# A change to a kernel

A Trainium2 kernel in raw Bass. Each change is traced through the code before it is run; then its result is given, and at the end why.

## The inputs

From the reference program:

~~~python
D_MODEL = 1024
BATCH = 1
SEQ = 2048
DEPTH = 1
DEC_BATCH = 1
DEC_SEQ = 64
PAST_LEN = 128
CHUNK = 64
HEAD_DIM = 64
MIX_WIDTH = D_MODEL
EPS = 1e-6
SCALE = HEAD_DIM ** -0.5
NEG = -1e30
A_HEADS = 8
A_LEFT_CHUNKS = 8
A_BAND = A_LEFT_CHUNKS + 1
A_CTX = A_LEFT_CHUNKS * CHUNK
MAX_REL = 128
A_WIDTH = A_HEADS * HEAD_DIM
B_HEADS = 8
B_KV_HEADS = 2
B_GROUP = B_HEADS // B_KV_HEADS
WINDOW = 128
B_LEFT_CHUNKS = WINDOW // CHUNK
B_BAND = B_LEFT_CHUNKS + 1
B_CTX = WINDOW
B_WIDTH = B_HEADS * HEAD_DIM
B_KV_WIDTH = B_KV_HEADS * HEAD_DIM
ROPE_THETA = 10000.0
IN_COLS = 3 * A_WIDTH + B_WIDTH + 2 * B_KV_WIDTH
IN_SPLITS = [A_WIDTH, 2 * A_WIDTH, 3 * A_WIDTH, 3 * A_WIDTH + B_WIDTH, 3 * A_WIDTH + B_WIDTH + B_KV_WIDTH]
D_FF = 2816
CONV_W = 3
kernel_name = "hybrid_chunkband_swa_sink_convffn_step"
_drawn_inputs = setup_inputs
def setup_inputs(seed: int = 0) -> dict:
    key = jax.random.key(seed)
    ks = jax.random.split(key, 21)
    def nrm(k, shape, scale=1.0):
        return scale * jax.random.normal(k, shape, jnp.float32)
    a_len = min(A_CTX, PAST_LEN)
    b_len = min(B_CTX, PAST_LEN)
    return {
        "x_prompt": nrm(ks[0], (BATCH, SEQ, D_MODEL)),
        "x_sample": nrm(ks[1], (DEC_BATCH, DEC_SEQ, D_MODEL)),
        "cache_a_k": nrm(ks[2], (DEPTH, DEC_BATCH, a_len, A_HEADS, HEAD_DIM)),
        "cache_a_v": nrm(ks[3], (DEPTH, DEC_BATCH, a_len, A_HEADS, HEAD_DIM)),
        "cache_b_k": nrm(ks[4], (DEPTH, DEC_BATCH, b_len, B_KV_HEADS, HEAD_DIM)),
        "cache_b_v": nrm(ks[5], (DEPTH, DEC_BATCH, b_len, B_KV_HEADS, HEAD_DIM)),
        "state_conv": nrm(ks[6], (DEPTH, DEC_BATCH, CONV_W - 1, D_FF)),
        "norm_attn": 1.0 + nrm(ks[7], (DEPTH, D_MODEL), 0.05),
        "w_in": nrm(ks[8], (DEPTH, D_MODEL, IN_COLS), D_MODEL ** -0.5),
        "q_norm_a": 1.0 + nrm(ks[9], (DEPTH, HEAD_DIM), 0.05),
        "k_norm_a": 1.0 + nrm(ks[10], (DEPTH, HEAD_DIM), 0.05),
        "rel_bias_a": nrm(ks[11], (DEPTH, A_HEADS, 2 * MAX_REL + 1), 0.1),
        "q_norm_b": 1.0 + nrm(ks[12], (DEPTH, HEAD_DIM), 0.05),
        "k_norm_b": 1.0 + nrm(ks[13], (DEPTH, HEAD_DIM), 0.05),
        "sinks_b": nrm(ks[14], (DEPTH, B_HEADS), 0.5),
        "w_out": nrm(ks[15], (DEPTH, MIX_WIDTH, D_MODEL), MIX_WIDTH ** -0.5),
        "norm_ffn": 1.0 + nrm(ks[16], (DEPTH, D_MODEL), 0.05),
        "w_gate_up": nrm(ks[17], (DEPTH, D_MODEL, 2 * D_FF), D_MODEL ** -0.5),
        "conv_w": nrm(ks[18], (DEPTH, CONV_W, D_FF), CONV_W ** -0.5),
        "conv_b": nrm(ks[19], (DEPTH, D_FF), 0.01),
        "w_down": nrm(ks[20], (DEPTH, D_FF, D_MODEL), D_FF ** -0.5),
    }
def setup_inputs(seed=0):
    import zlib
    import numpy as np
    out = dict(_drawn_inputs(seed))
    spreads = {}
    factors = {'q_norm_a': 8.0, 'rel_bias_a': 6.605, 'q_norm_b': 8.0, 'sinks_b': 64.0, 'conv_b': 8.0}
    for name, (base, spread) in spreads.items():
        noise = np.random.default_rng([zlib.crc32(name.encode()), seed]).standard_normal(out[name].shape)
        drawn = base * np.exp(spread * noise) if base else spread * noise
        out[name] = __import__('jax').numpy.asarray(drawn.astype(out[name].dtype))
    for name, factor in factors.items():
        out[name] = (out[name] * factor).astype(out[name].dtype)
    return out
~~~

## The kernel

This version passes the check below. Parts that the changes do not touch are left out, as marked.

~~~python
from contextlib import ExitStack
import concourse.bass as bass
from concourse import mybir
from concourse.alu_op_type import AluOpType as ALU
F32 = mybir.dt.float32
F32R = mybir.dt.float32r
BF16 = mybir.dt.bfloat16
ACT = mybir.ActivationFunctionType
AX = mybir.AxisListType
P = 128
D_MODEL = 1024
SEQ = 2048
DEC = 64
PAST = 128
TOKENS = SEQ + DEC
# ... lines 16 to 18 left out
HEADS = 8
# ... lines 20 to 24 left out
KD = D_MODEL // P
N_BLOCKS = 3
BLOCK = TOKENS // N_BLOCKS
KF = D_FF // P
SUBS = 2
SUB = BLOCK // SUBS
PASSES = ((0, 0), (0, 1), (1, 0))
ds = bass.ds
class Memory:
    def __init__(self, nc, ctx, stage, barrier=True):
        self.nc, self.ctx, self.stage, self.barrier, self.sems = nc, ctx, stage, barrier, []
        ctx.callback(self.clear)
    def clear(self):
        self.nc.clear_and_free_semaphores(self.sems)
        if self.barrier:
            self.nc.all_engine_barrier()
    def sbuf(self, name, shape, dtype=F32):
        return self.ctx.enter_context(self.nc.sbuf_tensor(f"{self.stage}_{name}", shape, dtype))
    def psum(self, name, shape, dtype=F32):
        return self.ctx.enter_context(self.nc.psum_tensor(f"{self.stage}_{name}", shape, dtype))
    def sem(self, name):
        self.sems.append(self.nc.alloc_semaphore(f"{self.stage}_{name}"))
        return self.sems[-1]
# ... lines 48 to 56 left out
PART_SIZES = (2, 4, 4, 4, 4, 4)
# ... lines 58 to 61 left out
class WeightSums:
    def __init__(self, m, pieces, w_quads, t_gu, t_dn, parts=None):
        self.nc, self.first, self.count = m.nc, pieces[0], pieces[1] - pieces[0]
        self.w_quads, self.t_gu, self.t_dn, self.list = w_quads, t_gu, t_dn, weight_pieces()
        self.parts = parts or [m.sbuf(f"quads{i}", [P, 2, 4, P], F32R) for i in range(3)]
        self.ld, self.st = ([m.sem(f"{n}{i}") for i in range(3)] for n in ("quads_ld", "w_st"))
        self.sum_ok, self.hi_ok, self.lo_ok = (m.sem(n) for n in ("wsum_ok", "whi_ok", "wlo_ok"))
    def load(self, n):
        at = n - self.first
        if at >= self.count:
            return
        if at > 2:
            self.nc.gpsimd.wait_ge(self.st[at % 3], 16 * (at // 3))
        self.nc.gpsimd.dma_start(self.parts[at % 3][:, 1].bitcast(F32), self.w_quads[n]).then_inc(self.ld[at % 3], 16)
# ... lines 76 to 104 left out
class Passed:
    def __init__(self, nc, ctx, w_quads, t_gu, t_dn):
        m = Memory(nc, ctx, "passed")
        self.prep = WeightSums(m, (PREPARED[0][0], PREPARED[1][1]), w_quads, t_gu, t_dn)
        with ExitStack() as before:
            self.last_operands = [before.enter_context(nc.sbuf_tensor(f"project_h1_{part}", [P, KD, P], F32R))[:] for part in ("hi", "lo")]
        self.raw = m.sbuf("raw", [P, HEADS + HEADS + 2, P])
        self.bias = m.sbuf("bias", [P, HEADS, 2 * P])
        self.far = m.sbuf("far", [P, HEADS, 2])
        self.ident = m.sbuf("ident", [P, P])
        self.raw0_ld, self.bias_ld, self.bias_sub, self.bias_set, self.last_st = (
            m.sem(n) for n in ("raw0_ld", "bias_ld", "bias_sub", "bias_set", "last_st"))
# ... lines 117 to 119 left out
def load_raw(eng, raw, q_a, k_a, qk_b, c, w, sem):
    by_heads = "f (a p) n -> p (f a) n"
    twice(eng, raw[:, 0:HEADS, 0:w], q_a[:, :, c:c + w].rearrange(by_heads, p=HEAD), sem)
    twice(eng, raw[:, HEADS:2 * HEADS, 0:w], k_a[:, :, c:c + w].rearrange(by_heads, p=HEAD), sem)
    twice(eng, raw[:, 2 * HEADS:, 0:w], qk_b[HEADS // 2:, :, c:c + w].rearrange(by_heads, p=HEAD), sem)
def project(nc, passed, x_tiles, x_rows, w_in, gains, gains_rope, rope_rows, ident, rel, q_a, k_a, qk_b, v_all, rel_rows):
    TILES = TOKENS // P + 1
# ... lines 127 to 129 left out
    COLS = 2304
    KP = 2
    PIECES = [(c, k) for c in range(NC) for k in range(0, KD, KP)]
    HA, HB = 16, 10
    with ExitStack() as ctx:
# ... lines 135 to 142 left out
        with ExitStack() as before:
            w_raw = before.enter_context(nc.sbuf_tensor("project_w_raw", [P, KD, COLS], F32))[:]
# ... lines 145 to 152 left out
        g_in = m.sbuf("g_in", [P, KD + 2])
# ... lines 154 to 170 left out
        const_ld, rope_ld, x_ld, xt_ld, cs_ld, rel_st = (
            m.sem(n) for n in ("const_ld", "rope_ld", "x_ld", "xt_ld", "cs_ld", "rel_st"))
        w_ld = [m.sem(f"w_ld{i}") for i in range(len(PIECES))]
        w_hi_ok, w_lo_ok = m.sem("w_hi_ok"), m.sem("w_lo_ok")
# ... lines 175 to 188 left out
        def _(sp):
            def load_x(t):
# ... lines 191 to 193 left out
                sp.dma_start(x_raw[:, :, 0:w], x_tiles[t, :, :, 0:w]).then_inc(x_ld, 16)
# ... lines 195 to 204 left out
            def load_w(n):
                c, k = PIECES[n]
                first, width = CHUNKS[c]
                sp.dma_start(raw_piece(n), w_in[:, KD * first + k * width:KD * first + (k + KP) * width].rearrange("p (a n) -> p a n", a=KP))\
                    .then_inc(w_ld[n], 16)
            def store_b(t):
                c0, w = place(t)
                sp.wait_ge(cpb_ok, 2 * (t + 1))
                sp.dma_start(qk_b[:, :, c0:c0 + w].rearrange("k p n -> p k n"), ot_b[:, :, 0:w])\
                    .then_inc(st_b if t + 1 < TILES else passed.last_st, 16)
            def store_a(t):
                c0, w = place(t)
                sp.wait_ge(cpa_ok, 2 * t + 1)
                sp.dma_start(q_a[:, :, c0:c0 + w].rearrange("k p n -> p k n"), ot_a[:, 0:4, 0:w])\
                    .then_inc(st_a if t + 1 < TILES else passed.last_st, 16)
                sp.wait_ge(cpa_ok, 2 * t + 2)
                sp.dma_start(k_a[:, :, c0:c0 + w].rearrange("k p n -> p k n"), ot_a[:, 4:8, 0:w])\
                    .then_inc(st_a if t + 1 < TILES else passed.last_st, 16)
            def store_v(t):
# ... lines 224 to 226 left out
                sp.dma_start(v_all[c0:c0 + w, :], v_sb[0:w, :])\
                    .then_inc(st_v if t + 1 < TILES else passed.last_st, 16)
            def load_attention():
# ... lines 230 to 233 left out
                sp.dma_start(passed.bias[:], bass.AP(rel_rows.tensor, P - 1, [[row - 1, P], [rel_rows.shape[2], HEADS], [1, 2 * P]]))\
                    .then_inc(passed.bias_ld, 16)
                sp.dma_start(passed.far[:], rel_rows[:, :, 0:2]).then_inc(passed.bias_ld, 16)
# ... lines 237 to 272 left out
        def _(pe):
            def chunk(t, c):
# ... lines 275 to 283 left out
                for k in range(KD):
                    if t == 0:
                        pe.wait_ge(w_lo_ok, c * KD + k + 1)
# ... lines 287 to 309 left out
            for t in range(TILES):
                chunk(t, QB)
                if t == 1:
                    pe.wait_ge(const_ld, 2 * 16)
# ... lines 314 to 326 left out
        def _(act):
# ... lines 328 to 340 left out
            def split_h(t):
                w = place(t)[1]
                act.wait_ge(x_ld, 16 * (t + 1))
# ... lines 344 to 346 left out
            def split_w(n):
                c, k = PIECES[n]
                first, width = CHUNKS[c]
                act.wait_ge(w_ld[n], 16)
                for i in range(KP):
                    nc.scalar.activation(w_hi[:, k + i, first:first + width], raw_piece(n)[:, i, :], ACT.Copy,
                                         scale=g_in[:, k + i:k + i + 1]).then_inc(w_hi_ok, 1)
# ... lines 354 to 367 left out
            def values(t, c, first, width, at):
                w = place(t)[1]
                if c == KV:
# ... lines 371 to 373 left out
                    else:
                        act.wait_ge(w_lo_ok, KP * len(PIECES))
# ... lines 376 to 394 left out
            nc.scalar.dma_start(g_in[:], gains).then_inc(const_ld, 16)
            nc.scalar.dma_start(ident_sb[:], ident).then_inc(const_ld, 16)
# ... lines 397 to 399 left out
            act.wait_ge(const_ld, 2 * 16)
# ... lines 401 to 435 left out
        def _(dve):
# ... lines 437 to 440 left out
            def low_w(n):
                c, k = PIECES[n]
                first, width = CHUNKS[c]
                for i in range(KP):
                    dve.wait_ge(w_hi_ok, KP * n + i + 1)
                    nc.vector.scalar_tensor_tensor(w_lo[:, k + i, first:first + width], raw_piece(n)[:, i, :],
                                                   g_in[:, k + i:k + i + 1],
                                                   w_hi[:, k + i, first:first + width].bitcast(F32), ALU.mult, ALU.subtract)\
                        .then_inc(w_lo_ok, 1)
# ... lines 450 to 547 left out
            dve.wait_ge(const_ld, 2 * 16)
            nc.vector.tensor_scalar(g_q[:], g_in[:, KD:KD + 1], SCALE, None, ALU.mult).then_inc(gains_ok, 1)
# ... lines 550 to 573 left out
            bias, far = passed.bias, passed.far
            dve.wait_ge(passed.bias_ld, 2 * 16)
            for h in range(HEADS):
                nc.vector.tensor_scalar(bias[:, h, :], bias[:, h, :], far[:, h, 0:1], None, ALU.subtract)\
                    .then_inc(passed.bias_sub, 1)
            dve.wait_ge(passed.bias_sub, HEADS)
            nc.vector.memset(bias[0:CHUNK, :, 2 * P - CHUNK:], NEG).then_inc(passed.bias_set, 1)
        @block.gpsimd
        def _(pool):
            pool.wait_ge(w_lo_ok, KP * len(PIECES))
# ... lines 584 to 590 stand in the diff
    FULL = 5
    NEAR = 2 * P
    HALF = FULL * P // 2
    KV_A, KV_B = HEADS, 2
    NKEY = KV_A + KV_B
    PAIRS_A, PAIRS_B = 4, 4
    T_BUFS = 6
    V_FEATURES = PAIRS_A * P + P
# ... lines 599 to 601 left out
    with ExitStack() as ctx:
        m = Memory(nc, ctx, "attend", barrier=False)
        v = m.sbuf("v", [P, TILES, V_FEATURES])
        keys = m.sbuf("keys", [P, NKEY, SEQ], F32R)
        raw, bias, ident_sb = passed.raw, passed.bias, passed.ident
        cache = m.sbuf("cache", [P, NKEY, P])
        raw_b = m.sbuf("raw_b", [P, HEADS, P])
        prep = passed.prep
# ... lines 610 to 628 left out
        ld, ld_b, const_ld, cache_ld = m.sem("ld"), m.sem("ld_b"), m.sem("const_ld"), m.sem("cache_ld")
# ... lines 630 to 633 left out
        s_ok, biased, max_ok, exp_ok, t_ok, t_act, t_dve, pv_ok, rden_ok, o_ok = (
            m.sem(n) for n in ("s_ok", "biased", "max_ok", "exp_ok", "t_ok", "t_act", "t_dve", "pv_ok", "rden_ok", "o_ok"))
        r_ok = m.sem("r_ok")
        o_st = [m.sem(f"o_st_{x}") for x in "ab"]
        def window(n, mixer):
            if n == TILES:
                return CACHE * P, 2 * P
            w = min(n + 1, FULL if mixer == "a" else 2)
            return (n + 1 - w) * P, w * P
        def first_tile(n, mixer):
            return window(n, mixer)[0] // P
# ... lines 645 to 648 left out
        def before(n, u, by=1):
# ... lines 650 to 654 left out
        def group_at(n, u, by=4):
            n, u = before(n, u, by)
# ... lines 657 to 661 left out
        def groups_before(n, u):
            return GROUPS * n + group_of(u)
# ... lines 664 to 682 left out
        block = ctx.enter_context(nc.Block())
        @block.sync
        def _(sp):
            by_heads = "f (a p) n -> p (f a) n"
            def load(n):
                c, w = place(n)
                load_raw(sp, raw, q_a, k_a, qk_b, c, w, ld)
                sp.dma_start(v[0:w, own_tile(n), :], v_all[c:c + w, :]).then_inc(ld, 16)
            def load_cache():
                twice(sp, cache[:, 0:KV_A, :], ka_cache.rearrange(by_heads, p=HEAD), cache_ld)
                twice(sp, cache[:, KV_A:, :], kb_cache.rearrange("(a p) n -> p a n", p=HEAD), cache_ld)
                sp.wait_ge(pv_ok, GROUPS * (FULL + 1))
                sp.dma_start(v[:, CACHE, 0:PAIRS_A * P], va_cache).then_inc(cache_ld, 16)
                sp.dma_start(v[:, CACHE, PAIRS_A * P:], vb_cache).then_inc(cache_ld, 16)
            def load_b(n):
                c, w = place(n)
                twice(sp, raw_b[:, :, 0:w], qk_b[0:PAIRS_B, :, c:c + w].rearrange(by_heads, p=HEAD), ld_b)
            def store(n, mixer):
                c, w = place(n)
                sp.wait_ge(o_ok, GROUPS * n + 2 * mixer + 2)
                half = slice(mixer * KD // 2, (mixer + 1) * KD // 2)
                sp.dma_start(oT[half, :, c:c + w].rearrange("k p n -> p k n"), o_t[mixer][:, :, 0:w])\
                    .then_inc(o_st[mixer], 16)
            load_b(0)
            sp.dma_start(v[:, 0, :], v_all[0:P, :]).then_inc(const_ld, 16)
            sp.wait_ge(passed.last_st, 4 * 16)
            for n in range(TILES):
                sp.wait_ge(lo_ok, 2 * (n + 1))
                load(n + 1)
                if n:
                    store(n - 1, 0)
                sp.wait_ge(lo_b_ok, n + 1)
                load_b(n + 1)
                if n:
# ... lines 717 to 722 stand in the diff
            for mixer in range(2):
                sp.wait_ge(o_st[mixer], 16 * (TILES + 1))
        @block.gpsimd
        def _(pool):
            for done, (out, value) in enumerate((
                    (mask_q[:], 0.0), (mask_k[:], 0.0),
                    (mask_q[0:1, CHUNK:], 1.0), (mask_q[32:33, 0:CHUNK], 1.0),
                    (mask_q[64:65, :], 1.0), (mask_q[96:97, :], 1.0),
# ... lines 731 to 774 left out
        def _(pe):
# ... lines 776 to 817 left out
            def values(n, g):
                k, c = last_unit(n, g), GROUPS * n + g
# ... lines 820 to 823 left out
                mixer = "a" if g < 2 else "b"
                tile, w = first_tile(n, mixer), window(n, mixer)[1] // P
# ... lines 826 to 839 left out
                last.then_inc(pv_ok, 1)
            pe.wait_ge(zero_ok, CLEARED)
            for n, u in steps:
# ... lines 843 to 845 left out
                if (n, u) == (0, 1):
                    pe.wait_ge(const_ld, 16)
# ... lines 848 to 851 left out
                if n or u > 1:
                    transposes(*before(n, u, 2))
            transposes(TILES, UNITS - 2)
            values(TILES, GROUPS - 2)
            transposes(TILES, UNITS - 1)
            values(TILES, GROUPS - 1)
        @block.scalar
        def _(act):
# ... lines 860 to 890 left out
            def copy_t(n, u):
                k = UNITS * n + u
                if k >= T_BUFS:
                    act.wait_ge(pv_ok, groups_before(*before(n, u, T_BUFS)) + 1)
# ... lines 895 to 897 left out
            def step(n, u):
# ... lines 899 to 902 left out
                if n or u > 1:
                    copy_t(*before(n, u, 2))
# ... lines 905 to 914 left out
            nc.scalar.dma_start(sink[:], sinks.rearrange("(a n) -> a n", a=1)).then_inc(sink_ld, 16)
            act.wait_ge(passed.raw0_ld, 6 * 16)
# ... lines 917 to 923 left out
        def _(dve):
# ... lines 925 to 931 left out
            def maxima(n, u):
                ps, _ = scores_of(n, u)
# ... lines 934 to 939 left out
            def invert(n, g):
                c = GROUPS * n + g
                dve.wait_ge(exp_ok, last_unit(n, g) + 1)
                if c > 1:
                    dve.wait_ge(pv_ok, c - 1)
                nc.vector.reciprocal(rden[c % 2][:], den[c % 2][:]).then_inc(rden_ok, 1)
            def copy_t(n, u):
                if is_whole(n, u):
                    k = UNITS * n + u
                    dve.wait_ge(pv_ok, groups_before(*before(n, u, T_BUFS)) + 1)
                    dve.wait_ge(t_ok, k + 1)
                    nc.vector.tensor_copy(prob_t[k % T_BUFS][:, 512:], t_fifth[:, 0:P]).then_inc(t_dve, 1)
            def copy_r(n, g):
                c = GROUPS * n + g
                dve.wait_ge(pv_ok, c + 1)
# ... lines 955 to 957 left out
            def divide(n, g):
                c, mixer = GROUPS * n + g, g // 2
                if n and g % 2 == 0:
                    dve.wait_ge(o_st[mixer], 16 * n)
                dve.wait_ge(r_ok, c + 1)
                out = o_t[mixer][:, 2 * (g % 2):2 * (g % 2) + 2, :].rearrange("p a n -> p (a n)")
# ... lines 964 to 986 left out
            dve.wait_ge(passed.bias_set, 1)
            for n, u in steps:
# ... lines 989 to 993 left out
                maxima(n, u)
                if group_at(n, u):
                    copy_r(*group_at(n, u))
                if n or u > 1:
                    copy_t(*before(n, u, 2))
                if group_at(n, u):
                    divide(*group_at(n, u))
            invert(TILES, GROUPS - 1)
# ... lines 1002 to 1015 stand in the diff
        self.w_ld = [m.sem(f"w_ld{s}") for s in range(RING)]
        self.raw_ld = [m.sem(f"raw_ld{s}") for s in range(RAW_RING)]
        self.h0_ld = {n: m.sem(f"h0_ld_{n}") for n in FIRST_ORDER[len(CARRIED):]}
        part = lambda n: self.work[:, n * BLOCK:(n + 1) * BLOCK]
        by_sub = lambda ap: ap.rearrange("p (a n) -> p a n", n=SUB)
        self.operands = lambda n: by_sub(self.work[:, n * BLOCK:(n + 2) * BLOCK])
        self.last_sq, self.last_t, self.last_r = part(1), by_sub(part(1)), by_sub(part(0))
        self.ssq, self.n_c, self.n_t, self.n_r = part(0), by_sub(part(1)), by_sub(part(2)), by_sub(part(3))
        self.h2, self.x_sq = [part(4), part(5), part(6)], part(7)
        self.stage = [self.operands(8), self.operands(10)]
        self.ones, self.g_in, self.g_x, self.eps = (self.small[:, i:j] for i, j in zip(SMALL, SMALL[1:]))
        self.p_raw, self.p_sum, self.s_all, self.y_raw = (self.operands(n) for n in (0, 2, 4, 6))
        self.c1, self.c2, self.sum2, self.sum3 = ([part(n)[:, j * SUB:(j + 1) * SUB] for j in range(2)] for n in (8, 9, 10, 11))
        self.carry, self.tail, self.state = (self.small[:, i * 2 * KF:(i + 1) * 2 * KF].rearrange("p (f n) -> p f n", n=2) for i in range(3))
        self.first_raw = {"A12": self.p_sum, "S1": self.s_all, "A22": self.y_raw, "S4": self.p_sum}
        flat = lambda first, count: self.big[:, first:first + count]
        self.o_hi, self.o_lo = (flat(i * KD * BLOCK, KD * BLOCK).rearrange("p (k n) -> p k n", n=BLOCK) for i in range(2))
        self.tiles = [flat(2 * KD * BLOCK + i * KD * P, KD * P).rearrange("p (k n) -> p k n", n=P) for i in range(4)]
        self.operand = {(n, lo): flat((2 * i + lo) * 2 * BLOCK, 2 * BLOCK).rearrange("p (k n) -> p k n", n=SUB)
                        for i, n in enumerate(CARRIED) for lo in range(2)}
        self.w = flat(4 * len(CARRIED) * BLOCK, 2 * RING * P)
# ... lines 1037 to 1043 stand in the diff
    NORMED = (None, (0, 2), (2, 5), (5, 8))
    SLOTS = 3
    with ExitStack() as ctx:
        m = Memory(nc, ctx, "combine")
        o_raw = [stage.rearrange("p k n -> p (k n)").rearrange("p (a n) -> p a n", a=2) for stage in kept.stage]
        o_hi = [m.sbuf("o_hi", [P, KD, BLOCK], F32R), kept.o_hi]
        o_lo = [m.sbuf("o_lo", [P, KD, BLOCK], F32R), kept.o_lo]
        x1 = [kept.x1, m.sbuf("x1", [P, KD, BLOCK])]
        x_sq = [kept.x_sq, m.sbuf("x_sq", [P, BLOCK])]
        ssq = [kept.ssq, m.sbuf("ssq", [P, BLOCK])]
        n_t, n_r, n_c = kept.n_t, kept.n_r, kept.n_c
        n_r2 = n_t
        h2 = kept.h2
        w_raw = [kept.w_raw[:, s * KD:(s + 1) * KD, :] for s in range(2)]
        w_hi, w_lo = kept.tiles[0:2], kept.tiles[2:4]
# ... lines 1059 to 1067 stand in the diff
        o_hi_ok, o_lo_ok = m.sem("o_hi_ok"), m.sem("o_lo_ok")
        eps_ok, gains_ok = m.sem("eps_ok"), m.sem("gains_ok")
        sq_ok, sum_ok, ms_ok = m.sem("sq_ok"), m.sem("sum_ok"), m.sem("ms_ok")
        ln_ok, r_ok, r2_ok, t_ok, c_ok = (m.sem(n) for n in ("ln_ok", "r_ok", "r2_ok", "t_ok", "c_ok"))
        h2_ok, x1_st = m.sem("h2_ok"), kept.x1_st
        first_ld = m.sem("first_ld")
        sums_ld, sums_st = ([m.sem(f"{n}{i}") for i in range(2)] for n in ("sums_ld", "sums_st"))
        sums_ok = m.sem("sums_ok")
        h2_st = [m.sem(f"h2_st{i}") for i in range(SLOTS)]
        steps = [(b, i) for b in range(N_BLOCKS) for i in range(PAIRS)]
# ... lines 1078 to 1080 left out
        lower = [quads[:, i * 2 * BLOCK:(i + 1) * 2 * BLOCK].bitcast(F32).rearrange("p (k n) -> p k n", n=SUB) for i in range(2)]
        first_stage = {"A11": kept.stage[0], "S3": kept.stage[1], "S2": lower[0]}
        def half_raw(n):
            return o_raw[n // 2 % 2][:].rearrange("p a n -> p (a n)")[:, n % 2 * BLOCK:(n % 2 + 1) * BLOCK].rearrange("p (a n) -> p a n", a=2)
# ... lines 1085 to 1087 left out
            for s in range(SLOTS):
                last = [k for k in rows if k % SLOTS == s]
                if last:
                    eng.wait_ge(h2_st[s], 16 * (max(last) // SLOTS + 1))
        block = ctx.enter_context(nc.Block())
        @block.sync
        def _(sp):
            def cols(b):
# ... lines 1096 to 1103 stand in the diff
                sp.wait_ge(o_lo_ok, 2 * KD + 2 * (n - 1) if n > 1 else 2 * (KD - PAIRS + 2 * n + 2))
                sp.dma_start(o_raw[n % 2][:], oT[2 * q:2 * q + 2, :, cols(b)].rearrange("k p n -> p k n"))\
# ... lines 1106 to 1113 stand in the diff
                part = slice(2 * c, 2 * c + 2)
                sp.dma_start(x1[b % 2][:, part, :], xT[part, :, cols(b)].rearrange("k p n -> p k n")).then_inc(x_ld[c], 16)
            def store_x1(b, i):
                for s in range(2):
                    for j in range(SUBS):
                        sp.wait_ge(x1_ok[s][j], PAIRS * b + i + 1)
                part = slice(2 * i, 2 * i + 2)
                sp.dma_start(x1T[part, :, cols(b)].rearrange("k p n -> p k n"), x1[b % 2][:, part, :]).then_inc(x1_st, 16)
            def store_h2(b, k):
                n = KD * b + k
                sp.wait_ge(h2_ok, n + 1)
                sp.dma_start(h2T[k, :, cols(b)], h2_at(b, k)).then_inc(h2_st[n % SLOTS], 16)
            def pass_on(b, i):
                if b == 0 or i == 0:
                    return
                for k in range(*NORMED[i]):
                    store_h2(b - 1, k)
                if b < LAST:
# ... lines 1132 to 1143 stand in the diff
            for b, i in steps:
                g = PAIRS * b + i
                if (b, i) != steps[-1]:
                    load_w(g + 1)
                if (b, i) == (LAST, 2):
                    sp.wait_ge(c_ok, LAST)
                    stored(sp, range(HALF_K, KD))
                    sp.dma_start(kept.first_raw["A12"], h2T[HALF_K:KD, :, 0:SUB].rearrange("k p n -> p k n")).then_inc(kept.h0_ld["A12"], 16)
                if b < LAST:
                    load_o(b + 1, i)
                if b or i:
                    store_x1(*((b, i - 1) if i else (b - 1, PAIRS - 1)))
                    pass_on(*((b, i - 1) if i else (b - 1, PAIRS - 1)))
                if b == 0:
                    load_x(1, i)
                if (b, i) == (LAST, 0):
                    sp.wait_ge(o_lo_ok, (N_BLOCKS + 1) * KD)
                    stored(sp, range(HALF_K))
                    sp.dma_start(first_stage["A11"], h2T[0:HALF_K, :, 0:SUB].rearrange("k p n -> p k n")).then_inc(first_ld, 16)
                if (b, i) == (LAST, 1):
                    sp.wait_ge(z_ok[1][1], PAIRS * LAST)
                    sp.dma_start(kept.weights(1).bitcast(F32), t_gu[0][2]).then_inc(kept.w_ld[4], 16)
            for s in range(2):
                sp.wait_ge(w_lo_ok[s], PAIRS * N_BLOCKS)
                sp.dma_start(kept.w_raw[:, s * HALF_K:(s + 1) * HALF_K, :], w_gu[0, 0][:, s * HALF_K:(s + 1) * HALF_K, :])\
                    .then_inc(kept.raw_ld[s * HALF_K], 16)
            pass_on(LAST, PAIRS - 1)
            sp.wait_ge(z_ok[0][1], PAIRS * N_BLOCKS)
            sp.dma_start(kept.weights(2).bitcast(F32), t_gu[0][1]).then_inc(kept.w_ld[8], 16)
            store_x1(LAST, PAIRS - 1)
# ... lines 1174 to 1176 left out
            sp.dma_start(kept.first_raw["S1"], h_sums[0, 0]).then_inc(kept.h0_ld["S1"], 16)
        @block.tensor
        def _(pe):
            def pair(b, i):
                g = b * PAIRS + i
                begin = isinstance(i, int) and b == 0
                order = [(s, j) for j in range(SUBS) for s in range(2)] if begin else [(s, j) for s in range(2) for j in range(SUBS)]
                for s, j in order:
                    if j == 0:
                        pe.wait_ge(w_lo_ok[s], g + 1)
# ... lines 1187 to 1190 left out
                    if begin and s == 0:
                        ready = lambda k: pe.wait_ge(o_lo_ok, KD * j + k + 1)
                    elif isinstance(i, int) and s == j == 0:
                        ready = lambda k: pe.wait_ge(o_lo_ok, KD * (b + 1) + k + 1)
# ... lines 1195 to 1197 left out
            def mean_square(b):
# ... lines 1199 to 1201 left out
                for j in range(SUBS):
                    last = nc.tensor.matmul(ms[:, j, 0:SUB], ones_sb[:], ssq[b % 2][:, j * SUB:(j + 1) * SUB],
                                            start=True, stop=True)
                last.then_inc(ms_ok, 1)
            for b in range(N_BLOCKS):
                pair(b, 0)
                if b == 1:
                    pe.wait_ge(const_ld, 32)
                if b:
                    mean_square(b - 1)
                with pe.Fori(1, PAIRS) as i:
                    pair(b, i)
        @block.scalar
        def _(act):
            nc.scalar.preload_act_table_set("natural_log_exp_and_others")
            def split_hi(s, g):
                act.wait_ge(w_ld[s], 16 * (g + 1))
                if g:
                    act.wait_ge(z_ok[s][1], g)
                nc.scalar.activation(w_hi[s][:], w_raw[s][:], ACT.Copy).then_inc(w_hi_ok[s], 1)
            def split_half(k, j):
                n = PAIRS * j + k // 2
                act.wait_ge(half_ld[n % PAIRS], 16 * (j + 1))
                nc.scalar.activation(o_hi[0][:, k, j * SUB:(j + 1) * SUB], half_raw(n)[:, k % 2, :], ACT.Copy).then_inc(o_hi_ok, 1)
            def split_o(b, k):
                n = PAIRS * (b - 1) + k // 2
                if b > 1:
                    act.wait_ge(z_ok[1][1], PAIRS * (b - 1))
                act.wait_ge(o_ld[n % 2], 16 * (n // 2 + 1))
                nc.scalar.activation(o_hi[b % 2][:, k, :], o_raw[n % 2][:, k % 2, :], ACT.Copy).then_inc(o_hi_ok, 1)
            def square(b, k):
                for j in range(SUBS):
                    act.wait_ge(x1_ok[k % 2][j], PAIRS * b + k // 2 + 1)
# ... lines 1235 to 1243 left out
                nc.scalar.activation(out[:], x1[b % 2][:, k, :], ACT.Square).then_inc(sq_ok, 1)
# ... lines 1245 to 1253 left out
            def split_first(name):
                act.wait_ge(z_ok[1][1], PAIRS * LAST)
# ... lines 1256 to 1270 left out
            for b, i in steps:
                for s in range(2):
                    if (b, i) != steps[-1]:
                        split_hi(s, PAIRS * b + i + 1)
# ... lines 1275 to 1277 left out
                    if (b, i, s) != (LAST, PAIRS - 1, 1):
# ... lines 1279 to 1287 left out
                    if (b, i, s) == (LAST, PAIRS - 1, 0):
                        act.wait_ge(kept.raw_ld[0], 16)
                        nc.scalar.activation(kept.weights(0)[:, 0], kept.w_raw[:, 0:HALF_K, :], ACT.Copy).then_inc(kept.w_hi_ok, 1)
        @block.vector
        def _(dve):
            def split_lo(s, g):
                dve.wait_ge(w_hi_ok[s], g + 1)
                nc.vector.tensor_tensor(w_lo[s][:], w_raw[s][:], w_hi[s][:].bitcast(F32), ALU.subtract)\
                    .then_inc(w_lo_ok[s], 1)
            def split_half(k, j):
                part = slice(j * SUB, (j + 1) * SUB)
                dve.wait_ge(o_hi_ok, j * KD + k + 1)
                nc.vector.tensor_tensor(o_lo[0][:, k, part], half_raw(PAIRS * j + k // 2)[:, k % 2, :],
                                        o_hi[0][:, k, part].bitcast(F32), ALU.subtract).then_inc(o_lo_ok, 1)
            def split_o(b, k):
                n = PAIRS * (b - 1) + k // 2
                dve.wait_ge(o_hi_ok, (b + 1) * KD + k + 1)
                nc.vector.tensor_tensor(o_lo[b % 2][:, k, :], o_raw[n % 2][:, k % 2, :],
                                        o_hi[b % 2][:, k, :].bitcast(F32), ALU.subtract).then_inc(o_lo_ok, 1)
            def add(b, i, s, j):
                if j == 0:
                    dve.wait_ge(x_ld[i], 16 * (b + 1))
                dve.wait_ge(z_ok[s][j], b * PAIRS + i + 1)
                part = x1[b % 2][:, 2 * i + s, j * SUB:(j + 1) * SUB]
# ... lines 1312 to 1329 left out
            def normed(b, k):
# ... lines 1331 to 1333 left out
                nc.vector.scalar_tensor_tensor(h2_at(b, k), x1[b % 2][:, k, :], g_x[:, k:k + 1],
# ... lines 1335 to 1364 left out
            dve.wait_ge(const_ld, 32)
            nc.vector.tensor_scalar(g_x[:], g_in[:], -0.5, None, ALU.mult).then_inc(gains_ok, 1)
            dve.wait_ge(gains_ok, 1)
            dve.wait_ge(eps_ok, 1)
            for b, i in steps:
                for s in range(2):
# ... lines 1371 to 1397 left out
                    if (b, i, s) == (LAST, PAIRS - 1, 0):
                        dve.wait_ge(kept.w_hi_ok, 1)
                        nc.vector.tensor_tensor(kept.weights(0)[:, 1], kept.w_raw[:, 0:HALF_K, :],
                                                kept.weights(0)[:, 0].bitcast(F32), ALU.subtract).then_inc(kept.w_lo_ok, 1)
        @block.gpsimd
        def _(pool):
            def first_sums():
                stored(pool, range(KD))
                for i, low in enumerate(lower):
                    pool.dma_start(low, h2T[i * HALF_K:(i + 1) * HALF_K, :, SUB:BLOCK].rearrange("k p n -> p k n")).then_inc(sums_ld[i], 16)
                pool.wait_ge(sums_ok, 2)
                pool.dma_start(h_sums[0, 0], lower[1]).then_inc(sums_st[0], 16)
                pool.wait_ge(sums_ok, 4)
                pool.dma_start(h_sums[0, 3], kept.stage[0]).then_inc(sums_st[1], 16)
# ... lines 1412 to 1419 left out
SMALL = (0, P, P + KD, P + 2 * KD, P + 2 * KD + 1)
CARRIED = ("A11", "S3", "S2")
RING = 24
RAW_RING = 16
# ... lines 1424 to 1427 left out
H_STAGE = {"A11": 0, "S2": 1, "S3": 2, "A12": 3, "S1": 0, "A22": 1, "S4": 3}
H_ORDER = ("A11", "S2", "S3", "A12", "S1", "A22", "S4")
# ... lines 1430 to 1432 left out
def ffn_schedule():
# ... lines 1434 to 1440 left out
    def group(kind, b, p, i):
        half = PART_SIZES[p] // 2
# ... lines 1443 to 1477 left out
def ffn(nc, kept, h2T, h_sums, x1T, w_gu, w_dn, t_gu, t_dn, conv, state, yT, gate_prompt, gate_sample):
# ... lines 1479 to 1546 left out
        due, after = {}, -1
# ... lines 1548 to 1566 left out
    with ExitStack() as ctx:
        m = Memory(nc, ctx, "ffn", barrier=False)
# ... lines 1569 to 1573 left out
        acc, w, w_raw = kept.x1, kept.w, kept.w_raw
# ... lines 1575 to 1584 left out
        const_ld, state_ld, y_st, gate_st = (m.sem(n) for n in ("const_ld", "state_ld", "y_st", "gate_st"))
# ... lines 1586 to 1591 left out
        raw_ld, w_ld = kept.raw_ld, kept.w_ld
        p_ld, p_st, p_sum_ok = m.sem("p_ld"), m.sem("p_st"), m.sem("p_sum_ok")
        w_hi_ok, w_lo_ok, h_hi_ok, h_lo_ok = kept.w_hi_ok, kept.w_lo_ok, kept.h_hi_ok, kept.h_lo_ok
# ... lines 1595 to 1622 left out
        def old_users(eng, u):
            b, k = divmod(u, Y_UNITS)
            before = [g for g in dn_groups if (groups[g]["b"], groups[g]["p"]) < (b, 0 if k < 2 else (k + 1) // 2)]
            if before:
                eng.wait_ge(prod_ok, at[(before[-1], 3)] + 1)
# ... lines 1628 to 1660 left out
        def _(sp):
            sp.dma_start(first_raw["A22"], h2T[HK:KD, :, T2].rearrange("k p n -> p k n")).then_inc(h0_ld["A22"], 16)
            for c in sorted(range(len(products)), key=lambda c: c - RAW_LEAD * is_plain(c)):
# ... lines 1664 to 1667 left out
                gu, half = it["kind"] == "gu", it["nk"]
                if is_plain(c):
# ... lines 1670 to 1672 left out
                    stage, _, old = raw_spots[c]
                    if old >= 0:
                        sp.wait_ge(w_lo_ok, old + 1)
                    sp.dma_start(raw(c), src).then_inc(raw_ld[stage], 16)
                    continue
                spot, _, old = spots[c]
# ... lines 1679 to 1682 left out
                if is_joint(g):
                    sp.dma_start(joint(c).bitcast(F32), t_dn[it["p"]][it["i"]]).then_inc(w_ld[spot], 16)
                else:
                    src = (t_gu[it["f"]] if gu else t_dn[it["p"]][it["i"]])[SUM_OF[q]]
                    sp.dma_start(weights(c).bitcast(F32), src).then_inc(w_ld[spot], 16)
        @block.gpsimd
        def _(pool):
            def sums(b):
                pool.wait_ge(h_lo_ok, HK * len(OPERANDS) * b)
                for k in range(HK):
                    n = HK * (b - 1) + k
                    pool.wait_ge(p_sum_ok, 4 * n)
                    for half in range(2):
                        pool.dma_start(p_raw[:, half, :], h2T[k + HK * half, :, b * BLOCK:(b + 1) * BLOCK]).then_inc(p_ld, 16)
# ... lines 1697 to 1708 left out
                    pool.dma_start(h_sums[b, :, :, k, :].rearrange("q p n -> p q n"), p_sum[:]).then_inc(p_st, 16)
            def load_h(b, name):
                before = [n for n in H_ORDER[:H_ORDER.index(name)] if H_STAGE[n] == H_STAGE[name]]
                if before:
                    pool.wait_ge(h_lo_ok, h_done(b, before[-1], HK - 1))
# ... lines 1714 to 1727 left out
            def load_acc(b, i):
# ... lines 1729 to 1731 left out
                pool.dma_start(acc[:, rows, :], x1T[rows, :, b * BLOCK:(b + 1) * BLOCK].rearrange("k p n -> p k n")).then_inc(acc_ld[i], 16)
# ... lines 1733 to 1741 left out
            pool.dma_start(conv_sb[:], conv).then_inc(const_ld, 16)
            pool.wait_ge(h_lo_ok, h_done(0, "A12", HK - 1))
            pool.dma_start(first_raw["S4"], h_sums[0, 3]).then_inc(h0_ld["S4"], 16)
            for k in range(KD):
                pool.wait_ge(last_h2, k + 1)
                pool.dma_start(h2T[k, :, LAST * BLOCK:], acc[:, k, :]).then_inc(last_st[k // 2], 16)
# ... lines 1748 to 1785 left out
        def _(pe):
# ... lines 1787 to 1803 left out
            for c, (g, q) in enumerate(products):
# ... lines 1805 to 1809 left out
                if is_plain(c):
                    pe.wait_ge(w_lo_ok, plain_before(c) + 1)
                else:
                    pe.wait_ge(w_ld[spots[c][0]], 16 * spots[c][1])
# ... lines 1814 to 1832 left out
        def _(act):
# ... lines 1834 to 1903 left out
            for c, (g, q) in enumerate(products):
# ... lines 1905 to 1911 left out
                if c == 2:
                    act.wait_ge(const_ld, 16)
# ... lines 1914 to 1942 left out
        def _(dve):
# ... lines 1944 to 1947 left out
            def low_w(c):
                dve.wait_ge(w_hi_ok, plain_before(c) + 1)
                nc.vector.tensor_tensor(weights(c)[:, 1], raw(c), weights(c)[:, 0].bitcast(F32),
                                        ALU.subtract).then_inc(w_lo_ok, 1)
# ... lines 1952 to 1988 left out
            def second_half(g):
# ... lines 1990 to 2007 left out
                nc.vector.tensor_scalar(carry[:, it["f"], :], gate[:, BLOCK:H + BLOCK], 1.0, None, ALU.mult).then_inc(carry_ok, 1)
# ... lines 2009 to 2079 left out
            def work(c):
# ... lines 2081 to 2084 left out
                if c == 2:
                    dve.wait_ge(const_ld, 16)
# ... lines 2087 to 2146 left out
            for c, (g, q) in enumerate(products):
# ... lines 2148 to 2150 left out
                if swapped:
                    evict(*products[c + 1], c + 1)
                work(c)
def encoder_step(nc, a):
    scratch = {name: nc.dram_tensor(f"{name}_scratch", shape, F32, kind="Internal").ap()
               for name, shape in (("q_a", (4, P, TOKENS)), ("rel_rows", (P, HEADS, 3 * P)), ("oT", (KD, P, TOKENS)),
                                   ("x1T", (KD, P, TOKENS)), ("h2T", (KD, P, TOKENS)))}
    t_gu = nc.dram_tensor("t_gu_scratch", (D_FF // P, 4, P, 2, KD // 2, P), F32, kind="Internal").ap()
# ... lines 2159 to 2174 stand in the diff
def kernel(**inputs):
    import numpy as np
    import concourse.bacc as bacc
    from concourse.bass_utils import run_bass_kernel_spmd
    x = {name: np.asarray(value) for name, value in inputs.items()}
    def tiles(w):
        k, n = w.shape
        return w.reshape(k // P, P, n // P, P).transpose(2, 1, 0, 3)
# ... lines 2183 to 2193 left out
    def head_pairs(w):
        return w.reshape(w.shape[0], 2, HEADS // 2, HEAD).transpose(0, 2, 1, 3).reshape(w.shape[0], -1)
# ... lines 2196 to 2207 left out
    arrays = dict(
        xT=np.concatenate([x["x_prompt"][0], x["x_sample"][0]]).T.reshape(KD, P, TOKENS),
# ... lines 2210 to 2215 left out
        all_ones=np.full((P, P), 1 / D_MODEL), ident=np.eye(P),
        ka_cache=x["cache_a_k"].reshape(PAST, width).T.reshape(-1, P, PAST),
        kb_cache=x["cache_b_k"].reshape(PAST, P).T,
        va_cache=x["cache_a_v"].reshape(PAST, width), vb_cache=x["cache_b_v"].reshape(PAST, P),
        rel=np.concatenate([np.repeat(rel[:, :1], MAX_REL - 1, 1), rel], 1),
        sinks=x["sinks_b"].reshape(2, HEADS // 2).T.reshape(-1),
        w_o=tiles(paired_rows(x["w_out"][0])).reshape(KD // 2, 2, P, KD, P), gains_ffn=cols(x["norm_ffn"]),
        w_gu=np.stack([tiles(gate), tiles(up)], 1),
# ... lines 2224 to 2227 left out
    returned = dict(k_a=(4, P, TOKENS), qk_b=(5, P, TOKENS), v_all=(TOKENS, 5 * P), yT=(KD, P, TOKENS),
                    gate_prompt=(P, KF, 2), gate_sample=(P, KF, 2))
    nc = bacc.Bacc("TRN2", target_bir_lowering=False, num_devices=1)
    arrays = {name: np.ascontiguousarray(value, dtype=np.float32) for name, value in arrays.items()}
    drams = {name: nc.dram_tensor(name, value.shape, F32, kind="ExternalInput").ap() for name, value in arrays.items()}
    drams |= {name: nc.dram_tensor(name, shape, F32, kind="ExternalOutput").ap() for name, shape in returned.items()}
# ... lines 2234 to 2236 left out
    k_a, k_b = got["k_a"].reshape(width, TOKENS).T, got["qk_b"][4].T
    v_a, v_b = got["v_all"][:, :width], got["v_all"][:, width:]
    last_a, last_b = slice(SEQ - 8 * CHUNK, SEQ), slice(SEQ - 2 * CHUNK, SEQ)
    heads = lambda t, rows: t[rows].reshape(1, 1, -1, t.shape[1] // HEAD, HEAD)
    conv_rows = lambda t: t.transpose(2, 1, 0).reshape(1, 1, 2, D_FF)
    sample = slice(SEQ, TOKENS)
    return tuple(np.ascontiguousarray(t) for t in (
        y[None, :SEQ], y[None, SEQ:],
        heads(k_a, last_a), heads(v_a, last_a), heads(k_b, last_b), heads(v_b, last_b),
        conv_rows(got["gate_prompt"]),
        heads(k_a, sample), heads(v_a, sample), heads(k_b, sample), heads(v_b, sample),
        conv_rows(got["gate_sample"])))
~~~

## The check

Each version is built for the chip and then run in the instruction-level simulator with its race detector on. The run must end, and the outputs must be finite and agree with the reference within bounds. A version can fail by a data race, a semaphore race, a deadlock, NaN or inf, wrong values, a read of memory that it has not written, or a refusal by the build. The simulator fills memory that was never written with NaN and refuses most reads of bytes that still belong to an earlier tile.

## Change 1, to the kernel above

~~~diff
--- before.py
+++ after.py
@@ -584,7 +584,7 @@
             prep.begin()
             for n in range(*PREPARED[0]):
                 prep.piece(n)
-def attend(nc, passed, q_a, k_a, qk_b, v_all, ka_cache, kb_cache, va_cache, vb_cache, sinks, oT):
+def attend(nc, passed, ahead, q_a, k_a, qk_b, v_all, ka_cache, kb_cache, va_cache, vb_cache, sinks, oT, w_o, gains, all_ones):
     TILES = SEQ // P
     UNITS, A_UNITS = 12, HEADS
     GROUPS = 4
@@ -717,6 +717,10 @@
                     store(n - 1, 1)
                 if n == CACHE_TILE - 1:
                     load_cache()
+            sp.wait_ge(pv_ok, GROUPS * TILES)
+            for mixer in range(2):
+                sp.wait_ge(o_st[mixer], 16 * (TILES - 1))
+            ahead.load(sp, oT, w_o, gains, all_ones)
             for n in (TILES - 1, TILES):
                 for mixer in range(2):
                     store(n, mixer)
@@ -1002,14 +1006,31 @@
             for g in (GROUPS - 2, GROUPS - 1):
                 copy_r(TILES, g)
                 divide(TILES, g)
+class Ahead:
+    def __init__(self, nc):
+        with ExitStack() as before:
+            self.x1, self.work, self.w_raw, self.small = (
+                before.enter_context(nc.sbuf_tensor(f"ahead_{name}", shape, F32)) for name, shape in (
+                    ("x1", [P, KD, BLOCK]), ("work", [P, 12 * BLOCK]), ("w_raw", [P, RAW_RING, P]), ("small", [P, SMALL[-1]])))
+        m = Memory(nc, ExitStack(), "ahead")
+        self.half_ld, self.w_ld = [m.sem(f"half_ld{q}") for q in range(KD // 2)], [m.sem(f"w_ld{s}") for s in range(2)]
+        self.const_ld = m.sem("const_ld")
+        self.sems = m.sems
+    def load(self, sp, oT, w_o, gains, all_ones):
+        half = lambda q: self.work[:, (8 + q) * BLOCK:(9 + q) * BLOCK].rearrange("p (a n) -> p a n", a=2)
+        for q in range(KD // 2):
+            sp.dma_start(half(q), oT[2 * q:2 * q + 2, :, 0:SUB].rearrange("k p n -> p k n")).then_inc(self.half_ld[q], 16)
+            if q == 0:
+                for s in range(2):
+                    sp.dma_start(self.w_raw[:, s * KD:(s + 1) * KD, :], w_o[0, s]).then_inc(self.w_ld[s], 16)
+        sp.dma_start(self.small[:, SMALL[1]:SMALL[2]], gains).then_inc(self.const_ld, 16)
+        sp.dma_start(self.small[:, SMALL[0]:SMALL[1]], all_ones).then_inc(self.const_ld, 16)
 class Carry:
-    def __init__(self, nc, ctx):
+    def __init__(self, nc, ctx, ahead):
         m = Memory(nc, ctx, "carry")
+        m.sbuf("reserved", [P, KD * BLOCK + 12 * BLOCK + RAW_RING * P + SMALL[-1]])
+        self.x1, self.work, self.w_raw, self.small = ahead.x1, ahead.work, ahead.w_raw, ahead.small
         self.big = m.sbuf("big", [P, 2 * KD * BLOCK + 4 * KD * P], F32R)
-        self.x1 = m.sbuf("x1", [P, KD, BLOCK])
-        self.w_raw = m.sbuf("w_raw", [P, RAW_RING, P])
-        self.work = m.sbuf("work", [P, 12 * BLOCK])
-        self.small = m.sbuf("small", [P, SMALL[-1]])
         self.ms = m.psum("ms", [P, SUBS, 512])
         self.x1_st, self.h_hi_ok, self.h_lo_ok, self.w_hi_ok, self.w_lo_ok = (
             m.sem(n) for n in ("x1_st", "h_hi_ok", "h_lo_ok", "w_hi_ok", "w_lo_ok"))
@@ -1037,7 +1058,7 @@
         self.y_lo = by_sub(flat(4 * len(CARRIED) * BLOCK + 2 * RING * P, BLOCK))
     def weights(self, c):
         return self.w[:, 8 * P * c:8 * P * (c + 1)].rearrange("p (a k n) -> p a k n", a=2, n=P)
-def combine(nc, kept, oT, xT, w_o, gains, all_ones, x1T, h2T, h_sums, w_gu,
+def combine(nc, kept, ahead, oT, xT, w_o, x1T, h2T, h_sums, w_gu,
             prep_range, w_quads, t_gu, t_dn):
     PAIRS = KD // 2
     LAST = N_BLOCKS - 1
@@ -1059,9 +1080,9 @@
         g_in, g_x, eps, ones_sb = kept.g_in, kept.g_x, kept.eps, kept.ones
         z = [[m.psum(f"z{s}{i}", [P, 512]) for i in range(2)] for s in range(2)]
         ms = kept.ms
-        const_ld = m.sem("const_ld")
-        o_ld, w_ld = ([m.sem(f"{n}{i}") for i in range(2)] for n in ("o_ld", "w_ld"))
-        x_ld, half_ld = ([m.sem(f"{n}{c}") for c in range(PAIRS)] for n in ("x_ld", "half_ld"))
+        const_ld, w_ld, half_ld = ahead.const_ld, ahead.w_ld, ahead.half_ld
+        m.sems += ahead.sems
+        o_ld, x_ld = [m.sem(f"o_ld{i}") for i in range(2)], [m.sem(f"x_ld{c}") for c in range(PAIRS)]
         w_hi_ok, w_lo_ok = ([m.sem(f"{n}{s}") for s in range(2)] for n in ("w_hi_ok", "w_lo_ok"))
         z_ok = [[m.sem(f"z_ok{s}{i}") for i in range(2)] for s in range(2)]
         x1_ok = [[m.sem(f"x1_ok{s}{i}") for i in range(2)] for s in range(2)]
@@ -1096,8 +1117,7 @@
                 return slice(b * BLOCK, (b + 1) * BLOCK)
             def load_w(g):
                 for s in range(2):
-                    if g:
-                        sp.wait_ge(w_lo_ok[s], g)
+                    sp.wait_ge(w_lo_ok[s], g)
                     sp.dma_start(w_raw[s][:], w_o[g % PAIRS, s]).then_inc(w_ld[s], 16)
             def load_o(b, q):
                 n = PAIRS * (b - 1) + q
@@ -1106,8 +1126,7 @@
                     .then_inc(o_ld[n % 2], 16)
             def load_half(q, j):
                 n = PAIRS * j + q
-                if j:
-                    sp.wait_ge(o_lo_ok, 2 * (n - PAIRS + 1))
+                sp.wait_ge(o_lo_ok, 2 * (n - PAIRS + 1))
                 cols = slice(j * SUB, (j + 1) * SUB)
                 sp.dma_start(half_raw(n), oT[2 * q:2 * q + 2, :, cols].rearrange("k p n -> p k n")).then_inc(half_ld[n % PAIRS], 16)
             def load_x(b, c):
@@ -1132,12 +1151,6 @@
                     sp.wait_ge(x1_st, 16 * PAIRS * b)
                     for c in (i - 1,) if i < PAIRS - 1 else (i - 1, i):
                         load_x(b + 1, c)
-            load_half(0, 0)
-            load_w(0)
-            for q in range(1, PAIRS):
-                load_half(q, 0)
-            sp.dma_start(g_in[:], gains).then_inc(const_ld, 16)
-            sp.dma_start(ones_sb[:], all_ones).then_inc(const_ld, 16)
             for q in range(PAIRS):
                 load_half(q, 1)
                 load_x(0, q)
@@ -2159,16 +2172,17 @@
     t_dn = [nc.dram_tensor(f"t_dn{p}_scratch", (KD // 2, P, 2, 1, 4, P) if size == 2 else (KD // 2, 4, P, 2, size // 2, P), F32, kind="Internal").ap()
             for p, size in enumerate(PART_SIZES)]
     h_sums = nc.dram_tensor("h_sums_scratch", (N_BLOCKS, 4, P, KD // 2, SUB), F32, kind="Internal").ap()
+    ahead = Ahead(nc)
     passing = ExitStack()
     passed = Passed(nc, passing, a["w_quads"], t_gu, t_dn)
     project(nc, passed, a["x_tiles"], a["x_rows"], a["w_in"], a["gains_in"], a["gains_rope"], a["rope_rows"], a["ident"], a["rel"],
             scratch["q_a"], a["k_a"], a["qk_b"], a["v_all"], scratch["rel_rows"])
-    attend(nc, passed, scratch["q_a"], a["k_a"], a["qk_b"], a["v_all"], a["ka_cache"], a["kb_cache"], a["va_cache"],
-           a["vb_cache"], a["sinks"], scratch["oT"])
+    attend(nc, passed, ahead, scratch["q_a"], a["k_a"], a["qk_b"], a["v_all"], a["ka_cache"], a["kb_cache"], a["va_cache"],
+           a["vb_cache"], a["sinks"], scratch["oT"], a["w_o"], a["gains_ffn"], a["all_ones"])
     passing.close()
     with ExitStack() as ctx:
-        kept = Carry(nc, ctx)
-        combine(nc, kept, scratch["oT"], a["xT"], a["w_o"], a["gains_ffn"], a["all_ones"], scratch["x1T"], scratch["h2T"],
+        kept = Carry(nc, ctx, ahead)
+        combine(nc, kept, ahead, scratch["oT"], a["xT"], a["w_o"], scratch["x1T"], scratch["h2T"],
                 h_sums, a["w_gu"], PREPARED[2], a["w_quads"], t_gu, t_dn)
         ffn(nc, kept, scratch["h2T"], h_sums, scratch["x1T"], a["w_gu"], a["w_dn"], t_gu, t_dn, a["conv"], a["state"],
             a["yT"], a["gate_prompt"], a["gate_sample"])
~~~

### Trace

1. Hunks in order.
 - `attend` gains `ahead`, `w_o`, `gains`, `all_ones`.
 - Its SP queue gains waits on `pv_ok` and `o_st`, then `ahead.load`, before the last four stores.
 - New class `Ahead`: four SBUF handles whose space is given back at once, and seven semaphores.
 - `Carry`: takes those handles and adds `reserved` ahead of `big`.
 - `combine`: takes `const_ld`, `w_ld`, `half_ld` from `ahead`; adds them to its clear list; drops the `if g` and `if j` guards; drops the first loads.
 - `encoder_step`: builds `Ahead` first and passes it along.

2. Addresses of the handles. BLOCK = 2112/3 = 704 and SUB = 352. In bytes per partition: `x1` 8·704·4 = 22528; `work` 12·704·4 = 33792, at 22528..56320; `w_raw` 16·128·4 = 8192, at 56320..64512; `small` 145·4 = 580, at 64512..65092. `reserved` has 5632+8448+2048+145 = 16273 words = 65092 bytes, the same extent. It is allocated after `passing.close()`, so it starts where `Ahead` started, with nothing else held. The first three sizes are multiples of 32, so rounding opens no gap between them. `big` and everything in `combine` then lie above. The Carry total does not grow beyond rounding.

3. What do the early loads overwrite during `attend`? The half loads write work blocks 8 to 11: 22528+8·2816 = 45056 up to 56320. With `w_raw` and `small` the range is 45056..65092 (less the unwritten eps word). Passed holds `parts` 3·4096 = 12288, `raw` 18·512 = 9216 (to 21504), `bias` 8192 (to 29696), `far` 64 (to 29760), `ident` 512 (to 30272). `v` follows: SEQ/P = 16 tiles of 640·4 = 2560 bytes, 30272..71232. `keys` begins at 71232, above 65092. So the loads touch only `v`, from (45056−30272)/2560 = tile 5.77 to (65092−30272)/2560 = tile 13.6.

4. Is `v` still read there? `sp.wait_ge(pv_ok, GROUPS * TILES)` is 64, and each `values(n, g)` increments once, in PE order; the Trainium skill's TensorE page says matmuls complete in program order. At 64 the values of n = 0..15 have ended. What remains is n = 16, whose `window` gives `CACHE * P, 2 * P`, hence two tiles from CACHE. The definition of CACHE is left out. The cache load waits `GROUPS * (FULL + 1)` = 24, meaning n = 0..5 are done. Tile n = 6 reads 2..6, so tiles 0 and 1 are exactly those free for good, which fits CACHE = 0 with the sample in tile 1. Both end by byte 35392, below 45056. Earlier DMA writes to tiles 5..13 were consumed by PE before `pv_ok`, so write after write is ordered as well.

5. Can SP's new wait deadlock? The stores of tiles 15 and 16 now follow it. DVE's `divide(16, ·)` waits `o_st` ≥ 256, which needs `store(15, ·)`. Does `pv_ok` = 64 need DVE beyond that divide? `values(15, 3)` needs the transposes and copies of unit (15, 11), which `before(n, u, 2)` places at step (16, 1). The divide of group (16, 0) cannot come before the units of that group have been scored and transposed, later on the same queue. `divide(15, ·)` needs 240, reached by stores 0..14, issued inside the loop at n = 1..15. `load(16)` and `load_b(16)` are also issued in the loop at n = 15. No cycle forms.

6. Does the `oT` read see finished data? Columns 0..351 belong to tiles 0, 1 and 2. The wait `o_st[mixer] >= 16 * (TILES - 1)` is 240 for each mixer; exactly 15 stores per mixer have been issued by then, so 240 is reached only when all of them have landed. The Trainium skill's DMA page warns that a count can be filled by a later transfer when two are in flight, and that only the full increment means landed; here no later store has been issued, so the value cannot be met early. Later stores write columns from 1920 on, disjoint from the read.

7. Do the loaded bytes sit where `combine` reads them? `kept.stage` is `operands(8)` and `operands(10)`; `half_raw(q)` for q = 0..3 picks stage 0 first half, stage 0 second half, then stage 1's, which is blocks 8, 9, 10, 11. `Ahead.load` uses `(8 + q) * BLOCK` with the same split a = 2. `w_raw[:, s*KD:(s+1)*KD]` matches `w_raw` in `combine`, and `w_o[0, s]` is [128, 8, 128] from the host reshape. `gains` goes to words 128..135 (`g_in`), `all_ones` to 0..127 (`ones`). `SMALL` and `RAW_RING` are module globals defined before any call runs. All are plain F32 DMAs on SP, SBUF to or from DRAM.

8. Semaphore values in `combine`. `w_ld[s]` holds 16 from `ahead`; `load_w(g + 1)` runs for g+1 = 1..11, and `split_hi(s, g)` waits 16·(g+1): 16, 32, up to 192. The dropped `if g` guard is harmless as g = 0 no longer occurs. `half_ld[q]` gets 16 ahead and 16 from `load_half(q, 1)`; that call waits `o_lo_ok` 2·(q+1), so the buffer's first half has been split before it is reloaded, and `split_half` waits 16·(j+1). `const_ld` reaches 32 from two DMAs, and DVE and PE wait 32. Every consumer of the early loads waits here, across the stage change.

9. Does something clear those semaphores between? `Memory(nc, ExitStack(), "ahead")` registers `clear` on a stack that is never closed, so it does not run. `attend` clears only its own list and `passing.close()` only Passed's. `m.sems += ahead.sems` extends `combine`'s list in place, and its callback clears them once, after its block. Seven more semaphores are live through `project` and `attend`; the printed families there give no sign of running out, though the full total cannot be formed.

10. Do other writers in `combine` reach the ahead bytes while loads are in flight? `load_x(0, q)` writes `x1`, at 0..22528. Norm temporaries are blocks 0 to 7. `load_o` and the A11 staging reuse blocks 8 to 11 only behind `o_lo_ok`. Attention's users of the lower bytes are cut off by the barrier in `passing.close()`. The old SP prologue carried no wait other threads relied upon except its increments, all reproduced.

11. Forecast: the riskiest new access is the write over tiles 5 to 13 of `v` while attention still has the sample tile to run. `sp.wait_ge(pv_ok, GROUPS * TILES)` closes it, with the cache window in the first two tiles. The residual doubt is the unseen CACHE line and unseen allocations. No fault was found, so a pass is expected.

Verdict before the run: it passes the check (chance of passing: 86 in 100).

### Result

The version passed the check. It also gave the right result on a Trainium2 chip.

## Why change 1 passed

A near version read memory that it had not written, or went out of bounds:

~~~text
RuntimeError: Attempt to read data for sbuf tensor carry_work (id: 91) accessed memory that's potentially conflicting with
  - ahead_work (line 1016, 
~~~

From that version to this one:

~~~diff
--- before.py
+++ after.py
@@ -1007,12 +1007,10 @@
                 copy_r(TILES, g)
                 divide(TILES, g)
-def carried(sbuf):
-    return (sbuf("x1", [P, KD, BLOCK]), sbuf("work", [P, 12 * BLOCK]), sbuf("w_raw", [P, RAW_RING, P]),
-            sbuf("small", [P, SMALL[-1]]), sbuf("big", [P, 2 * KD * BLOCK + 4 * KD * P], F32R))
 class Ahead:
     def __init__(self, nc):
         with ExitStack() as before:
-            _, self.work, self.w_raw, self.small, _ = carried(
-                lambda name, shape, dtype=F32: before.enter_context(nc.sbuf_tensor(f"ahead_{name}", shape, dtype)))
+            self.x1, self.work, self.w_raw, self.small = (
+                before.enter_context(nc.sbuf_tensor(f"ahead_{name}", shape, F32)) for name, shape in (
+                    ("x1", [P, KD, BLOCK]), ("work", [P, 12 * BLOCK]), ("w_raw", [P, RAW_RING, P]), ("small", [P, SMALL[-1]])))
         m = Memory(nc, ExitStack(), "ahead")
         self.half_ld, self.w_ld = [m.sem(f"half_ld{q}") for q in range(KD // 2)], [m.sem(f"w_ld{s}") for s in range(2)]
@@ -1029,7 +1027,9 @@
         sp.dma_start(self.small[:, SMALL[0]:SMALL[1]], all_ones).then_inc(self.const_ld, 16)
 class Carry:
-    def __init__(self, nc, ctx):
+    def __init__(self, nc, ctx, ahead):
         m = Memory(nc, ctx, "carry")
-        self.x1, self.work, self.w_raw, self.small, self.big = carried(m.sbuf)
+        m.sbuf("reserved", [P, KD * BLOCK + 12 * BLOCK + RAW_RING * P + SMALL[-1]])
+        self.x1, self.work, self.w_raw, self.small = ahead.x1, ahead.work, ahead.w_raw, ahead.small
+        self.big = m.sbuf("big", [P, 2 * KD * BLOCK + 4 * KD * P], F32R)
         self.ms = m.psum("ms", [P, SUBS, 512])
         self.x1_st, self.h_hi_ok, self.h_lo_ok, self.w_hi_ok, self.w_lo_ok = (
@@ -2182,5 +2182,5 @@
     passing.close()
     with ExitStack() as ctx:
-        kept = Carry(nc, ctx)
+        kept = Carry(nc, ctx, ahead)
         combine(nc, kept, ahead, scratch["oT"], a["xT"], a["w_o"], scratch["x1T"], scratch["h2T"],
                 h_sums, a["w_gu"], PREPARED[2], a["w_quads"], t_gu, t_dn)
~~~

The place where the change could most easily have broken is the hand-over of bytes from one stage to the next. `Ahead.load` writes the first weights of `w_o`, the gains, the ones and four half tiles while `attend` runs; `combine` reads them later. The simulator refuses most reads through a tensor whose bytes still belong to another one, and that rule comes from the check and from the message.

The line that keeps it right is `self.x1, self.work, self.w_raw, self.small = ahead.x1, ahead.work, ahead.w_raw, ahead.small`: the reads go through the same handles that the DMAs wrote. `m.sbuf("reserved", ...)` only holds the extent, 16273 words or 65092 bytes, so that `big` and the later tensors lie above it; nothing reads it.

The near version allocated the same shapes a second time, with `carried(m.sbuf)`. Its message names a read of `carry_work` that conflicts with `ahead_work`: the bytes had been written under the old name. The likely reader is `split_half` through `half_raw(n)`, since `kept.stage` is a view of `work`; the message does not print the instruction.

Writing over attention's `v` is kept safe by `sp.wait_ge(pv_ok, GROUPS * TILES)`.

The trace in hindsight. Steps 1 and 2 hold what decided it: `Carry` takes the handles of `Ahead`, and the same extent is reserved. Step 7 compares addresses and never says that the tensor's name matters, which is what the near run shows.

Step 3 is false in one detail: besides the eps word, `Ahead.load` leaves the eight words of `g_x` (136..143 of `small`) unwritten, so its writes end at byte 65056; the tiles of `v` that it touches stay 5 to 13. Step 4 rested on the left-out definition of CACHE and inferred tiles 0 and 1, and step 10 rested on left-out writers; the pass settles both for the simulator, and the correct result on the chip agrees. Step 9's semaphore total, which could not be formed, is settled by the build.

To carry over. When a load is moved into an earlier stage and its bytes are handed on, check that the later stage reads through the tensor that the load wrote, not through a new allocation at the same address, and that the extent stays reserved.
